# A change to a kernel

A Trainium2 kernel in Tile. Each change is traced through the code before it is run; then its result is given, and at the end why.

## The inputs

From the reference program:

~~~python
D_MODEL = 1024
BATCH = 1
SEQ = 512
DEPTH = 2
N_MIXERS = 2
SSM_GROUP = 16
SSM_GROUPS = D_MODEL // SSM_GROUP
SSM_STATE = 64
DT_MIN = 1e-3
DT_MAX = 1e-1
SSM_C_STD = 0.5
SB_HEADS = 16
SB_HEAD_DIM = D_MODEL // SB_HEADS
Q_BLOCK = 128
FFN_HIDDEN = -(-8 * D_MODEL // (3 * 256)) * 256
DEEPNORM_ALPHA = (2 * DEPTH) ** 0.25
DEEPNORM_BETA = (8 * DEPTH) ** -0.25
LN_EPS = 1e-5
N_SSM_LAYERS = (DEPTH + 1) // 2
N_SB_LAYERS = DEPTH // 2
A_GROUPS = 8
A_GROUP_DIM = 64
A_WIDTH = A_GROUPS * A_GROUP_DIM
A_CHUNK = 128
B_HEADS = 8
B_HEAD_DIM = 64
B_WIDTH = B_HEADS * B_HEAD_DIM
B_BRANCHES = ((128, 1), (512, 4), (2048, 16))
B_BLOCK = 128
C_HEADS = 4
C_DK = 128
C_DV = 256
C_GATE_RANK = 16
C_TAU = 16.0
C_CHUNK = 64
D_FF = 2816
CONV_W = 3
EPS = 1e-6
NEG = -1e30
N_EVEN = (DEPTH + 1) // 2
N_ODD = DEPTH // 2
EVEN_IN = 2 * A_WIDTH + 3 * B_WIDTH
ODD_IN = 2 * C_HEADS * C_DK + 2 * C_HEADS * C_DV + C_GATE_RANK
_drawn_inputs = setup_inputs
def setup_inputs(seed=0):
    out = dict(first_inputs(seed))
    for name, value in second_inputs(seed + 1).items():
        if name != "x":
            out[name + "_2"] = value
    return out
def setup_inputs(seed=0):
    import zlib
    import numpy as np
    out = dict(_drawn_inputs(seed))
    spreads = {}
    factors = {'ssm_a_re': 8.0,
     'ev_a_ln_g_2': 3.069,
     'ev_a_ln_b_2': 8.0,
     'ev_q_g_2': 8.0,
     'ev_k_g_2': 8.0,
     'ffn_conv_b_2': 6.837}
    for name, (base, spread) in spreads.items():
        noise = np.random.default_rng([zlib.crc32(name.encode()), seed]).standard_normal(out[name].shape)
        drawn = base * np.exp(spread * noise) if base else spread * noise
        out[name] = __import__('jax').numpy.asarray(drawn.astype(out[name].dtype))
    for name, factor in factors.items():
        out[name] = (out[name] * factor).astype(out[name].dtype)
    return out
~~~

## The kernel

This version passes the check below. Parts that the changes do not touch are left out, as marked.

~~~python
import math
from contextlib import ExitStack
import numpy as np
import concourse.bass as bass
import concourse.tile as tile
from concourse import mybir
F32 = mybir.dt.float32
F32R = mybir.dt.float32r
BF16 = mybir.dt.bfloat16
I32 = mybir.dt.int32
AF = mybir.ActivationFunctionType
ALU = mybir.AluOpType
AX = mybir.AxisListType
PSUM = bass.MemoryType.PSUM
P = 128
T = 512
NM = 8
HALF = T // 2
FT = 22
FSPLIT = ((0, 8), (8, 7), (15, 7))
PI = math.pi
TWO_PI = 6.283185
ALPHA = 4.0 ** 0.25
PARAMS = ([(f"{n}{j}", NM) for n in ("lmg", "lmb", "lfg", "lfb", "nmg", "nfg") for j in (0, 1)]
          + [(f"cw{j}{k}", FT) for j in (0, 1) for k in range(3)] + [(f"cb{j}", FT) for j in (0, 1)]
          + [("dsk", NM), ("ba", 4), ("hg", 2)])
NPAR = sum(n for _, n in PARAMS)
class Kern:
    def __init__(self, tc, ins, out, ctx):
        self.tc, self.nc, self.i, self.out = tc, tc.nc, ins, out
        self.g = ctx.enter_context(tc.tile_pool(name="glob", bufs=1))
        self.ps = ctx.enter_context(tc.tile_pool(name="psum", bufs=1, space=PSUM))
        self.n = 0
        self.ctx = ctx
        self.ph = None
        self.consts()
    def nm(self, s):
        self.n += 1
        return f"{s}_{self.n}"
    def gt(self, tag, shape, dt=F32, bufs=1):
        return self.g.tile(shape, dt, name=self.nm(tag), tag=tag, bufs=bufs)
    def pt(self, tag, shape=(P, T), dt=F32, bufs=1):
        return self.ph.tile(list(shape), dt, name=self.nm(tag), tag=tag, bufs=bufs)
    def wt(self, tag, dt, bufs):
        return self.w.tile([P, 1024], dt, name=self.nm(tag), tag=tag, bufs=bufs)
    def open_weights(self):
        self.w = self.ctx.enter_context(self.phase("weights"))
    def scr(self, dt=F32):
        return self.gt("scr", [P, T], dt, bufs=7)
    def mm(self):
        return self.ps.tile([P, T], F32, name=self.nm("mm"), tag="mm", bufs=4)
    def aux(self):
        return self.ps.tile([P, T], F32, name=self.nm("aux"), tag="aux", bufs=4)
    def phase(self, name):
        return self.tc.tile_pool(name=name, bufs=1, reuse_waits="tile")
    def consts(self):
        nc = self.nc
        self.ident = self.gt("ident", [P, P])
        nc.gpsimd.memset(self.ident, 0.0)
        nc.gpsimd.affine_select(self.ident, self.ident, pattern=[[-1, P]], compare_op=ALU.not_equal,
                                fill=1.0, base=0, channel_multiplier=1)
        self.identb = self.gt("identb", [P, P], BF16)
        nc.vector.tensor_copy(self.identb, self.ident)
        self.mean = self.gt("mean", [P, 1])
        nc.gpsimd.memset(self.mean, 1.0 / 1024.0)
        self.mean1 = self.gt("mean1", [P, P], F32R)
        nc.gpsimd.memset(self.mean1.bitcast(F32), 1.0 / 128.0)
        self.ones = self.gt("ones", [P, P])
        nc.gpsimd.memset(self.ones, 1.0)
    def load(self, tag, shape, ap, eng=None, pool=None):
        t = (pool or self.g).tile(list(shape), F32, name=self.nm(tag), tag=tag, bufs=1)
        (eng or self.nc.gpsimd).dma_start(t, ap)
        return t
    def preload(self, func, after):
        ins = self.nc.scalar.preload_act_table(func)
        self.tc.add_manual_dep(after.ins, ins.ins.name, mybir.DependencyInfo(
            mybir.DependencyClass.NoSync, mybir.DependencyReason.DATA), reason="table order")
    def weight(self, ap, cols=1024):
        nc = self.nc
        raw = self.wt("wr", F32, 3)
        nc.sync.dma_start(raw[:, :cols], ap)
        hi, lo = self.wt("wh", F32R, 4), self.wt("wl", F32R, 4)
        nc.scalar.activation(hi[:, :cols], raw[:, :cols], AF.Copy)
        nc.vector.tensor_sub(lo[:, :cols], raw[:, :cols], hi[:, :cols])
        return hi, lo
    def split(self, src, hi, lo, eng=None):
        self.nc.scalar.activation(hi, src, AF.Copy)
        self.nc.vector.tensor_sub(lo, src, hi)
    def mm3(self, ps, wts, xh, xl, c0=0, c1=T, first=True, last=True):
        nc = self.nc
        tot = sum(nk for _, _, nk in wts)
        done = 0
        for (wh, wl), k0, nk in wts:
            for j in range(nk):
                k = k0 + j
                s = slice(j * P, (j + 1) * P)
                st = first and done == 0
                done += 1
                en = last and done == tot
                nc.tensor.matmul(ps[:, c0:c1], wh[:, s], xh[k][:, c0:c1], start=st, stop=False)
                nc.tensor.matmul(ps[:, c0:c1], wh[:, s], xl[k][:, c0:c1], start=False, stop=False)
                nc.tensor.matmul(ps[:, c0:c1], wl[:, s], xh[k][:, c0:c1], start=False, stop=en)
    def linear(self, blocks, xh, xl, evict, split_first=0, group=1):
        n = len(blocks)
        i = 0
        if split_first:
            ws = [blocks[j]() for j in range(split_first)]
            pss = [self.mm() for _ in range(split_first)]
            for h in (0, 1):
                for j in range(split_first):
                    self.mm3(pss[j], ws[j], xh, xl, h * HALF, (h + 1) * HALF)
            for j in range(0, split_first, group):
                evict(j, pss[j:j + group])
            i = split_first
        while i < n:
            pss = []
            for j in range(group):
                w = blocks[i + j]()
                ps = self.mm()
                self.mm3(ps, w, xh, xl)
                pss.append(ps)
            evict(i, pss)
            i += group
    def out_linear(self, blocks, xh, xl, kind, g=None, b=None, alpha=1.0, rg=None):
        nc, v = self.nc, self.v
        ln = kind in ("ln", "lnrms")
        rms = kind == "rms"
        acc1 = acc2 = m0 = None
        if ln:
            acc1 = self.gt("acc1", [P, T], bufs=1)
        if ln or rms:
            acc2 = self.gt("acc2", [P, T], bufs=1)
        def stats(m, c):
            if m == 0:
                if ln:
                    nc.scalar.activation(acc1[:, c], v[0][:, c], AF.Copy)
                return nc.scalar.activation(acc2[:, c], v[0][:, c], AF.Square)
            if ln:
                nc.vector.tensor_add(acc1[:, c], acc1[:, c], v[m][:, c])
            sq = self.scr()
            ins = nc.scalar.activation(sq[:, c], v[m][:, c], AF.Square)
            nc.vector.tensor_add(acc2[:, c], acc2[:, c], sq[:, c])
            return ins
        full = slice(0, T)
        for m in range(NM):
# ... lines 146 to 148 left out
            if m < NM - 1:
                ps = self.mm()
                self.mm3(ps, w, xh, xl)
                if ln and m == 0:
                    nc.vector.scalar_tensor_tensor(v[0], v[0], alpha, ps, op0=ALU.mult, op1=ALU.add)
                    vr = self.scr(F32R)
                    nc.scalar.activation(vr, v[0], AF.Copy)
                    pm = self.aux()
                    nc.tensor.matmul(pm, self.mean1, vr, start=True, stop=True)
                    m0 = self.gt("m0", [P, T], bufs=1)
                    nc.scalar.activation(m0, pm, AF.Copy)
                    nc.vector.tensor_sub(v[0], v[0], m0)
                else:
                    nc.vector.tensor_add(v[m], v[m], ps)
                if kind != "none":
# ... lines 164 to 172 left out
            for h in (0, 1):
# ... lines 174 to 183 left out
                if kind == "lnrms":
                    for j in range(NM):
# ... lines 186 to 189 left out
                        nc.scalar.activation(sq[:, c], v[j][:, c], AF.Square)
                        nc.vector.tensor_add(acc2[:, c], acc2[:, c], sq[:, c])
                if kind in ("rms", "lnrms"):
                    self.rms_half(h, acc2, rg, nxh, nxl)
        self.xh, self.xl = nxh, nxl
    def small(self, n=4, dt=F32):
        return self.gt("small", [P, n], dt, bufs=24)
    def rstd(self, var, n):
        nc = self.nc
        yi = self.small(n, I32)
        nc.vector.tensor_scalar(yi, var.bitcast(I32), -0.5, float(0x5F3759DF), op0=ALU.mult, op1=ALU.add)
        y = yi.bitcast(F32)
        for _ in range(3):
            t = self.small(n)
            nc.vector.tensor_mul(t, y, y)
            nc.vector.scalar_tensor_tensor(t, t, -0.5, var, op0=ALU.mult, op1=ALU.mult)
            z = self.small(n)
            nc.vector.scalar_tensor_tensor(z, t, 1.5, y, op0=ALU.add, op1=ALU.mult)
            y = z
        return y
    def colsum(self, accs, h):
        nc = self.nc
        st = self.aux()
        n = 2 * len(accs)
        for a, acc in enumerate(accs):
            for tb in (0, 1):
                k = 2 * a + tb
                t0 = h * HALF + tb * P
                nc.tensor.matmul(st[:, k:k + 1], acc[:, t0:t0 + P], self.mean, start=True, stop=True)
        d = self.small(n)
        nc.vector.tensor_copy(d, st[:, :n])
        return d
    def spread(self, rows):
        nc = self.nc
        bc = self.aux()
        for a, r in enumerate(rows):
            for tb in (0, 1):
                dg = self.gt("diag", [P, P], bufs=4)
                nc.vector.tensor_scalar(dg, self.ident, r[:, tb:tb + 1], None, op0=ALU.mult)
                c0 = a * HALF + tb * P
                nc.tensor.matmul(bc[:, c0:c0 + P], self.ones, dg, start=True, stop=True)
        return [bc[:, a * HALF:(a + 1) * HALF] for a in range(len(rows))]
    def ln_half(self, h, acc1, acc2, g, b, nxh, nxl, rms_next):
        nc, v = self.nc, self.v
        c = slice(h * HALF, (h + 1) * HALF)
# ... lines 235 to 240 left out
        for m in range(NM):
# ... lines 242 to 245 left out
            if not rms_next:
                self.split(v[m][:, c], nxh[m][:, c], nxl[m][:, c])
    def rms_half(self, h, acc2, rg, nxh, nxl):
        nc, v = self.nc, self.v
        c = slice(h * HALF, (h + 1) * HALF)
        q = self.colsum([acc2], h)
        nc.vector.tensor_scalar(q, q, 1e-6, None, op0=ALU.add)
        r = self.rstd(q, 2)
        rb, = self.spread([r])
        for m in range(NM):
            y = self.scr()[:, :HALF]
            nc.vector.scalar_tensor_tensor(y, v[m][:, c], rg[:, m:m + 1], rb, op0=ALU.mult, op1=ALU.mult)
            self.split(y, nxh[m][:, c], nxl[m][:, c])
    def ffn(self, gname, uname, dname, layer, conv=None, **norm):
        nc = self.nc
        with self.phase(f"ffn{self.n}") as self.ph:
            hh = [None] * FT
            hl = [None] * FT
            def block(name, f):
                return lambda: [(self.weight(self.i[name][layer, f]), 0, 8)]
            blocks = [b for f in range(FT) for b in (block(gname, f), block(uname, f))]
            def evict(j, pss):
                f = j // 2
                s = self.scr()
                if conv is None:
                    nc.scalar.activation(s, pss[0], AF.Silu)
                else:
                    cw, cb = conv
                    nc.scalar.activation(s, pss[0], AF.Identity, scale=cw[2][:, f:f + 1], bias=cb[:, f:f + 1])
                    nc.vector.scalar_tensor_tensor(s[:, 1:], pss[0][:, :T - 1], cw[1][:, f:f + 1], s[:, 1:],
                                                   op0=ALU.mult, op1=ALU.add)
                    nc.vector.scalar_tensor_tensor(s[:, 2:], pss[0][:, :T - 2], cw[0][:, f:f + 1], s[:, 2:],
                                                   op0=ALU.mult, op1=ALU.add)
                    nc.scalar.activation(s, s, AF.Silu)
                nc.vector.tensor_mul(s, s, pss[1])
                hh[f] = self.pt("hh", dt=F32R, bufs=FT)
                hl[f] = self.pt("hl", dt=F32R, bufs=FT)
                self.split(s, hh[f], hl[f])
            self.linear(blocks, self.xh, self.xl, evict, split_first=4, group=2)
            def dblock(m):
                return lambda: [(self.weight(self.i[dname][layer, m][:, k0 * P:(k0 + nk) * P], nk * P), k0, nk)
                                for k0, nk in FSPLIT]
            self.out_linear([dblock(m) for m in range(NM)], hh, hl, **norm)
    def simple_blocks(self, name, n):
        return [(lambda m=m: [(self.weight(self.i[name][m]), 0, 8)]) for m in range(n)]
    def vexp(self, x, sp):
        nc = self.nc
        ni, nf, r, p, two = sp(I32), sp(), sp(), sp(), sp()
# ... lines 294 to 312 left out
    def ssm_params(self):
        nc, i = self.nc, self.i
        G = 64
        cnt = [0]
        def sp(dt=F32):
            cnt[0] += 1
            return self.pt(f"sp{cnt[0]}", [P, G], dt)
        V = nc.vector
        raw = self.load("spraw", [P, 3 * G], i["sp"], eng=nc.sync, pool=self.ph)
        ldt, are, aim = (raw[:, k * G:(k + 1) * G] for k in range(3))
        dt, _ = self.vexp(ldt, sp)
# ... lines 324 to 330 left out
        c1 = 6.28125
# ... lines 332 to 341 left out
        sn, sh = sp(), sp()
# ... lines 343 to 352 left out
        pr, pi = self.pr, self.pi
# ... lines 354 to 358 left out
        V.tensor_scalar(cs, cm1, 1.0, None, op0=ALU.add)
# ... lines 360 to 370 left out
        cre, cim, t2 = sp(), sp(), sp()
# ... lines 372 to 374 left out
        V.tensor_mul(cre, cre, den)
        V.tensor_mul(cim, nim, lre)
        V.tensor_mul(t2, nre, aim)
        V.tensor_sub(cim, cim, t2)
        V.tensor_mul(cim, cim, den)
        tmp = [self.pt(f"pt{k}", [P, 8, G]) for k in (0, 1)]
        def cmul(o_r, o_i, ar, ai, br, bi, n):
            bb = lambda x: x[:, None, :].to_broadcast([P, n, G])
            x, y = tmp[0][:, :n], tmp[1][:, :n]
            V.tensor_mul(x, ar, bb(br))
            V.tensor_mul(y, ai, bb(bi))
            V.tensor_sub(o_r, x, y)
            V.tensor_mul(x, ar, bb(bi))
            V.tensor_mul(y, ai, bb(br))
            V.tensor_add(o_i, x, y)
        cmul(pr[:, 2:3], pi[:, 2:3], pr[:, 1:2], pi[:, 1:2], pr[:, 1], pi[:, 1], 1)
        cmul(pr[:, 3:5], pi[:, 3:5], pr[:, 1:3], pi[:, 1:3], pr[:, 2], pi[:, 2], 2)
        cmul(pr[:, 5:9], pi[:, 5:9], pr[:, 1:5], pi[:, 1:5], pr[:, 4], pi[:, 4], 4)
        cmul(self.qr, self.qi, pr[:, 0:8], pi[:, 0:8], cre, cim, 8)
        V.tensor_scalar(self.qi, self.qi, self.sgn, None, op0=ALU.mult)
        V.tensor_scalar(pr[:, 1:9], pr[:, 1:9], self.nsgn, None, op0=ALU.mult)
        V.tensor_scalar(pi[:, 1:9], pi[:, 1:9], -1.0, None, op0=ALU.mult)
        m2 = sp()
        V.tensor_mul(m2, mag, mag)
        V.tensor_mul(m2, m2, m2)
        V.tensor_mul(self.rho, m2, m2)
    def ssm_tables(self, o):
        nc = self.nc
        ph = self.scr()
        v3 = lambda t: t.rearrange("p (g c) -> p g c", c=64)
        nc.vector.tensor_tensor(v3(ph), self.v8[:, 8 * o:8 * o + 8, None].to_broadcast([P, 8, 64]),
                                self.iota[:, None, :].to_broadcast([P, 8, 64]), op=ALU.mult)
        ki = self.scr(I32)
        nc.vector.tensor_copy(ki, ph)
        nc.vector.tensor_sub(ph, ph, ki)
        s, c = self.gt("xl", [P, T], bufs=NM), self.gt("xh", [P, T], bufs=NM)
        nc.scalar.activation(s, ph, AF.Sin, scale=self.sgn2pi)
        nc.scalar.activation(c, ph, AF.Abs)
        nc.scalar.activation(c, c, AF.Sin, scale=-TWO_PI, bias=self.hpi)
        return c, s
    def ssm_mats(self, o, toep, half):
        nc = self.nc
        V = nc.vector
        G8 = slice(8 * o, 8 * o + 8)
        u, bc = self.inp[o]
        b1, b2, c1, c2 = (bc[:, k * P:(k + 1) * P].rearrange("p (g h) -> p g h", h=16) for k in range(4))
        cn = self.pt("cn", [P, 8, 16], bufs=2)
        V.tensor_scalar(cn, c1, self.nsgn, None, op0=ALU.mult)
        def outer(eng, tag, bufs, tab, vec):
            t = self.pt(tag, [P, 1024], bufs=bufs)
            eng.tensor_tensor(t.rearrange("p (g j h) -> p g j h", g=8, j=8),
                              tab.rearrange("p j g -> p g j")[:, :, :, None].to_broadcast([P, 8, 8, 16]),
                              vec[:, :, None, :].to_broadcast([P, 8, 8, 16]), op=ALU.mult)
            return t
        rev = lambda t: t[:, 0:8, G8][:, ::-1]
        m1 = outer(V, "m1", 2, rev(self.qr), b1)
        m2 = outer(V, "m2", 1, rev(self.qi), b2)
        V.tensor_add(m1, m1, m2)
        n1 = outer(nc.gpsimd, "n1", 4, self.pr[:, 1:9, G8], c1)
        n2 = outer(nc.gpsimd, "n2", 1, self.pi[:, 1:9, G8], c2)
        nc.gpsimd.tensor_add(n1, n1, n2)
        gs = lambda t, g: t[:, g * P:(g + 1) * P]
        bt = self.pt("bt", [P, 1024], bufs=3)
        for hf in (0, 1):
            ps = self.mm()
            for g in range(4):
                nc.tensor.transpose(gs(ps, g), gs(m1, 4 * hf + g), self.ident)
            nc.scalar.activation(bt[:, hf * T:(hf + 1) * T], ps, AF.Copy)
        ps = self.aux()
        for g in range(8):
            nc.tensor.matmul(ps[:, 16 * g:16 * g + 16], gs(m1, g), cn[:, g], start=True, stop=True)
        nc.scalar.activation(toep[:, half * P:(half + 1) * P], ps[:, :P], AF.Copy)
        return u, bt, n1
    def ssm_pair(self, q):
        nc = self.nc
        c7 = self.pt("c7", [P, 2 * P], bufs=2)
        mats = [self.ssm_mats(2 * q + k, c7, k) for k in (0, 1)]
        tp = self.toep[q % len(self.toep)]
        for j in range(8):
            n = 16 * (j + 1)
            nc.sync.dma_start(tp[0:n].rearrange("p (g m) -> p g m", g=16)[:, :, 16 * j:16 * j + 16],
                              c7[P - n:P].rearrange("p (g h) -> p g h", g=16))
        for k in (0, 1):
            self.mats[2 * q + k] = (tp[:, k * 1024:(k + 1) * 1024], *mats[k])
    def after(self, ins, prev):
        if prev is not None:
            self.tc.add_manual_dep(ins.ins, prev.ins.name, mybir.DependencyInfo(
                mybir.DependencyClass.NoSync, mybir.DependencyReason.DATA), reason="order on the engine")
        return ins
    def ssm_states(self, o):
        nc = self.nc
        V = nc.vector
        G8 = slice(8 * o, 8 * o + 8)
        tp, u, bt, n12 = self.mats[o]
        co, sn = self.tab[o]
        w = self.aux()
        for g in range(8):
            nc.tensor.matmul(w[:, 64 * g:64 * g + 64], bt[:, g * P:(g + 1) * P], u[:, 64 * g:64 * g + 64],
                             start=True, stop=True)
        a, b = self.scr(), self.scr()
        V.tensor_mul(a, co, w)
        V.tensor_mul(b, sn, w)
        wr = self.aux()
        nc.tensor.matmul(wr, self.ident, a, start=True, stop=False)
        nc.tensor.matmul(wr, self.swap, b, start=False, stop=True)
        dec = self.scr()
        d3 = dec.rearrange("p (g c) -> p g c", c=64)
        nc.scalar.activation(d3, self.rho[:, G8, None].to_broadcast([P, 8, 64]), AF.Copy)
        nc.scalar.activation(d3[:, :, 0:1], self.rho[:, G8, None], AF.Copy, scale=0.0)
        r = self.scr()
        V.tensor_tensor_scan(r, dec, wr, 0.0, op0=ALU.mult, op1=ALU.add)
        a, b = self.scr(), self.scr()
        V.tensor_mul(a, co, r)
        self.dve_last = V.tensor_mul(b, sn, r)
        st = self.aux()
        nc.tensor.matmul(st, self.ident, a, start=True, stop=False)
        self.pe_last = nc.tensor.matmul(st, self.nswap, b, start=False, stop=True)
        ts = self.tst[o % len(self.tst)]
        nc.scalar.activation(ts[:, :, 1:65], st.rearrange("p (g c) -> p g c", c=64), AF.Copy)
    def ssm_out(self, o):
        nc = self.nc
        tp, u, bt, n12 = self.mats[o]
        ts = self.tst[o % len(self.tst)]
        y = self.mm()
        for g in range(8):
            yg = y[:, 64 * g:64 * g + 64]
            gs = slice(g * P, (g + 1) * P)
            ins = nc.tensor.matmul(yg, tp[:, gs], u[:, 64 * g:64 * g + 64], start=True, stop=False)
            if g == 0:
                self.after(ins, self.pe_last)
            nc.tensor.matmul(yg, n12[:, gs], ts[:, g, 0:64], start=False, stop=True)
        yo = self.pt("yo", bufs=2)
        nc.scalar.activation(yo, y, AF.Copy)
        yd = self.dr.tile([P, T], F32, name=self.nm("yd"), tag="yd", bufs=4)
        nc.sync.dma_start(yd, yo)
        yt = self.yt[o] = self.pt("yt", bufs=4)
        for j in range(8):
            nc.sync.dma_start(yt[:, j * 64:(j + 1) * 64],
                              yd[16 * j:16 * j + 16].rearrange("h (g c) -> g h c", g=8))
    def ssm_gelu(self, o):
        nc = self.nc
        nat = lambda t: t.rearrange("p (c j) -> p j c", j=8)
        h = self.scr()
        ins = nc.vector.scalar_tensor_tensor(nat(h), nat(self.v[o]), self.dsk[:, o:o + 1],
                                             self.yt[o].rearrange("p (j c) -> p j c", j=8),
                                             op0=ALU.mult, op1=ALU.add)
        self.after(ins, self.dve_last)
        nc.scalar.activation(h, h, AF.Gelu_apprx_tanh)
        self.xh[o] = self.gt("xh", [P, T], F32R, bufs=8)
        self.xl[o] = self.gt("xl", [P, T], F32R, bufs=8)
        self.split(h, self.xh[o], self.xl[o])
    def ssm(self):
        nc = self.nc
        self.xh, self.xl = [None] * NM, [None] * NM
        with self.phase("ssm") as self.ph, self.tc.tile_pool(name="ssmd", bufs=1, space=bass.MemoryType.DRAM) as self.dr:
            self.sgn = self.pt("sgn", [P, 1])
            self.nsgn = self.pt("nsgn", [P, 1])
            self.hpi = self.pt("hpi", [P, 1])
            self.sgn2pi = self.pt("sgn2pi", [P, 1])
# ... lines 534 to 543 left out
            for name, val in (("swap", 1.0), ("nswap", -1.0)):
                t = self.pt(name, [P, P])
                nc.gpsimd.memset(t, 0.0)
                for base in (64, -64):
                    nc.gpsimd.affine_select(t, t, pattern=[[-1, P]], compare_op=ALU.not_equal, fill=val,
                                            base=base, channel_multiplier=1)
                setattr(self, name, t)
            self.toep = [self.pt(f"toep{k}", [P, 2048]) for k in (0, 1)]
            for t in self.toep:
                nc.gpsimd.memset(t, 0.0)
            self.tst = [self.pt(f"tst{k}", [P, 8, 65]) for k in range(4)]
            for t in self.tst:
                nc.gpsimd.memset(t[:, :, 0:1], 0.0)
            main = self.ph
            for n, sh in (("v8", [P, 64]), ("rho", [P, 64]), ("pr", [P, 9, 64]), ("pi", [P, 9, 64]),
                          ("qr", [P, 8, 64]), ("qi", [P, 8, 64])):
                setattr(self, n, self.pt(n, sh))
            with self.phase("ssmp") as self.ph:
                self.ssm_params()
            self.ph = main
            self.inp = {}
            for o in range(NM):
                u, bc = self.pt("u", bufs=6), self.pt("bc", bufs=4)
                nc.sync.dma_start(u, self.i["U"][:, o * T:(o + 1) * T])
                nc.sync.dma_start(bc, self.i["bc"][o])
                self.inp[o] = (u, bc)
            self.load_params()
            self.load_x(split=False)
            with self.phase("ssmo") as self.ph:
                self.tab, self.mats, self.yt = {}, {}, {}
                steps = {"T": lambda o: self.tab.__setitem__(o, self.ssm_tables(o)), "B": self.ssm_states,
                         "C": self.ssm_out, "D": self.ssm_gelu}
                for st in "T0 A0 T1 B0 A1 T2 T3 C0 B1 A2 D0 C1 B2 A3 D1 C2 B3 D2 C3 D3".split():
                    f, q = st[0], int(st[1])
                    if f == "A":
                        self.ssm_pair(q)
                    else:
                        steps[f](2 * q)
                        steps[f](2 * q + 1)
        self.open_weights()
        with self.phase("glu") as self.ph:
            zh, zl = [None] * NM, [None] * NM
            def evict(j, pss):
                s = self.scr()
                nc.scalar.activation(s, pss[1], AF.Sigmoid)
                nc.vector.tensor_mul(s, s, pss[0])
                m = j // 2
                zh[m] = self.pt("zh", dt=F32R, bufs=NM)
                zl[m] = self.pt("zl", dt=F32R, bufs=NM)
                self.split(s, zh[m], zl[m])
            bl = self.simple_blocks("glu", 16)
            self.linear([b for m in range(NM) for b in (bl[m], bl[m + 8])], self.xh, self.xl, evict, group=2)
            self.out_linear(self.simple_blocks("ssm_wo", NM), zh, zl, "ln", self.lmg[0], self.lmb[0], ALPHA)
    def group(self, blocks, xh, xl, halves=False):
        ws = [b() for b in blocks]
        pss = [self.mm() for _ in ws]
        if halves:
            for h in (0, 1):
                for w, ps in zip(ws, pss):
                    self.mm3(ps, w, xh, xl, h * HALF, (h + 1) * HALF)
        else:
            for w, ps in zip(ws, pss):
                self.mm3(ps, w, xh, xl)
        return pss
    def split_psum(self, ps, tag, bufs, scale=1.0):
        nc = self.nc
        hi = self.pt(tag + "h", dt=F32R, bufs=bufs)
        lo = self.pt(tag + "l", dt=F32R, bufs=bufs)
        nc.scalar.activation(hi, ps, AF.Copy)
        nc.vector.tensor_sub(lo, ps, hi)
        return hi, lo
    def values(self, ps, hi, lo):
        nc = self.nc
        vt = self.scr()
        nc.scalar.activation(vt, ps, AF.Copy)
        tr = self.aux()
        for tb in range(4):
            nc.tensor.transpose(tr[:, tb * P:(tb + 1) * P], vt[:, tb * P:(tb + 1) * P], self.ident)
        src = tr.rearrange("p (t e d) -> p t e d", t=4, e=2)
        dst = lambda t, e: t[:, :, 128 * e:128 * e + 64]
        for e in (0, 1):
            nc.scalar.activation(dst(hi, e), src[:, :, e], AF.Copy)
            nc.vector.tensor_sub(dst(lo, e), src[:, :, e], dst(hi, e))
    def value_tiles(self, n=2):
        res = []
        for k in range(n):
            hl = []
            for nm in ("h", "l"):
                t = self.pt(f"vz{nm}{k}", [P, 4, 192], F32R)
                self.nc.gpsimd.memset(t.bitcast(F32)[:, :, 64:128], 0.0)
                hl.append(t)
            res.append(hl)
        return res
    def transposed(self, w, qb, wt):
        nc = self.nc
        tr = self.aux()
        for j in range(qb + 1):
            nc.tensor.transpose(tr[:, j * P:(j + 1) * P], w[:, j * P:(j + 1) * P], self.ident)
        for j in range(qb + 1):
            h, l = wt[j]
            c = slice((qb - j) * P, (qb - j + 1) * P)
            nc.scalar.activation(h[:, c], tr[:, j * P:(j + 1) * P], AF.Copy)
            nc.vector.tensor_sub(l[:, c], tr[:, j * P:(j + 1) * P], h[:, c])
    def new_wt(self):
        return [[self.pt(f"wt{n}{j}", [P, T - j * P], F32R, bufs=2) for n in ("h", "l")] for j in range(4)]
# ... lines 649 to 651 left out
        last = None
# ... lines 653 to 714 left out
    def token_proj(self, units, xh, xl):
        nc = self.nc
        ws = [self.weight(u) for u in units]
        pss = [self.mm() for _ in range(4)]
        for half in (0, 1):
            for k in range(NM):
                wh, wl = ws[k // 2]
                c = slice((k % 2) * T, (k % 2) * T + T)
                for tb in (2 * half, 2 * half + 1):
# ... lines 724 to 726 left out
                    nc.tensor.matmul(pss[tb], xl[k][:, t], wh[:, c], start=False, stop=k == NM - 1)
        return pss
    def gmlp(self, oh, ol):
        nc, i = self.nc, self.i
        V = nc.vector
        gb = [self.load(n, [P, T], i[n].broadcast_to([P, T]), eng=nc.sync, pool=self.ph) for n in ("ev_ln_g", "ev_ln_b")]
        wr = self.wt("wr", F32, 3)
        nc.sync.dma_start(wr, i["ev_ws"])
        nc.gpsimd.affine_select(wr, wr, pattern=[[0, 8], [1, P]], compare_op=ALU.is_ge, fill=0.0, base=0,
                                channel_multiplier=-1)
        wsh, wsl = self.pt("wsh", [P, 1024], F32R), self.pt("wsl", [P, 1024], F32R)
        self.split(wr, wsh, wsl)
        bs = self.load("bs", [8, P], i["ev_bs"], eng=nc.sync, pool=self.ph)
        bsh, bsl = self.pt("bsh", [8, P], F32R), self.pt("bsl", [8, P], F32R)
# ... lines 741 to 769 left out
        bl = self.simple_blocks("ev_u", 4)
        def evict(a, pss):
            u = self.scr()
            nc.scalar.activation(u, pss[0], AF.Gelu)
            mx = self.aux()
            row = lambda b: b[:, None, :].to_broadcast([8, 4, P])
            nc.tensor.matmul(mx, sel[:, a * P:(a + 1) * P], row(bsh), start=True, stop=False)
            for n in range(4):
                for e in (0, 1):
                    c = slice(64, 192) if e else slice(0, 64)
                    d = mx[0:P if e else 64, n * P:(n + 1) * P]
                    w = slice((2 * a + e) * P, (2 * a + e + 1) * P)
                    nc.tensor.matmul(d, vh[:, a, n, c], wsh[:, w], start=False, stop=False)
                    nc.tensor.matmul(d, vh[:, a, n, c], wsl[:, w], start=False, stop=False)
                    nc.tensor.matmul(d, vl[:, a, n, c], wsh[:, w], start=False, stop=False)
            nc.tensor.matmul(mx, sel[:, a * P:(a + 1) * P], row(bsl), start=False, stop=True)
            V.tensor_mul(u, u, mx)
            oh[a], ol[a] = self.out_pair(u)
        self.linear(bl, self.xh, self.xl, evict)
    def out_pair(self, src):
        h = self.op.tile([P, T], F32R, name=self.nm("oh"), tag="oh", bufs=NM)
        l = self.op.tile([P, T], F32R, name=self.nm("ol"), tag="ol", bufs=NM)
        self.split(src, h, l)
        return h, l
    def dilated_masks(self):
        nc = self.nc
        ps = self.aux()
# ... lines 797 to 816 left out
    def dilated(self, oh, ol):
        nc, i = self.nc, self.i
        V = nc.vector
# ... lines 820 to 883 left out
    def even(self):
        with self.phase("evout") as self.op:
            oh, ol = [None] * NM, [None] * NM
            with self.phase("gmlp") as self.ph:
                self.gmlp(oh, ol)
            with self.phase("dil") as self.ph:
                self.dilated(oh, ol)
            self.out_linear(self.simple_blocks("ev_wo", NM), oh, ol, "rms", rg=self.nfg[0])
# ... lines 892 to 922 left out
        ps = self.mm()
# ... lines 924 to 933 left out
    def gla_head(self, h, pq, pk, vs):
        nc = self.nc
        V = nc.vector
# ... lines 937 to 945 left out
        V.tensor_scalar(la, x, ba, 0.0, op0=ALU.add, op1=ALU.min)
        V.tensor_sub(la, la, l)
        V.tensor_tensor_scan(b, self.reset, la, 0.0, op0=ALU.mult, op1=ALU.add)
# ... lines 949 to 974 left out
        at = self.aux()
# ... lines 976 to 986 left out
        S = None
# ... lines 988 to 990 left out
        for tb in range(4):
# ... lines 992 to 998 left out
            for a in (0, 1):
# ... lines 1000 to 1005 left out
                if n < 7:
# ... lines 1007 to 1011 left out
                    if n == 0:
                        S = self.pt("S", [P, 256], bufs=2)
                        nc.scalar.activation(S, kv, AF.Copy)
                    else:
                        S1 = self.pt("S", [P, 256], bufs=2)
                        V.scalar_tensor_tensor(S1, S, dec[:, n:n + 1], kv, op0=ALU.mult, op1=ALU.add)
                        S = S1
# ... lines 1019 to 1032 left out
    def gla(self):
        nc, i = self.nc, self.i
        with self.phase("gla") as self.ph:
# ... lines 1036 to 1061 left out
            self.out_linear(self.simple_blocks("od_wo", NM), oh, ol, "rms", rg=self.nfg[1])
    def load_x(self, split=True):
        nc = self.nc
        self.v = []
        for m in range(NM):
            t = self.gt("v", [P, T], bufs=NM)
            nc.sync.dma_start(t, self.i["xT"][m * P:(m + 1) * P, :])
            self.v.append(t)
        if split:
            self.xh = [self.gt("xh", [P, T], F32R, bufs=8) for _ in range(NM)]
            self.xl = [self.gt("xl", [P, T], F32R, bufs=8) for _ in range(NM)]
            for m in range(NM):
                self.split(self.v[m], self.xh[m], self.xl[m])
    def rms_only(self, rg):
        acc2 = self.gt("acc2", [P, T], bufs=1)
        self.nc.scalar.activation(acc2, self.v[0], AF.Square)
        for m in range(1, NM):
            sq = self.scr()
            self.nc.scalar.activation(sq, self.v[m], AF.Square)
            self.nc.vector.tensor_add(acc2, acc2, sq)
        for h in (0, 1):
            self.rms_half(h, acc2, rg, self.xh, self.xl)
    def store(self):
        for m in range(NM):
            self.nc.sync.dma_start(self.out[m * P:(m + 1) * P, :], self.v[m])
    def load_params(self):
        t = self.load("par", [P, NPAR], self.i["par"], eng=self.nc.sync)
        col = {}
        c = 0
        for name, n in PARAMS:
            col[name] = t[:, c:c + n]
            c += n
        self.lmg, self.lmb, self.lfg, self.lfb, self.nmg, self.nfg, self.cb = (
            [col[f"{n}{j}"] for j in (0, 1)] for n in ("lmg", "lmb", "lfg", "lfb", "nmg", "nfg", "cb"))
        self.cw = [[col[f"cw{j}{k}"] for k in range(3)] for j in (0, 1)]
        self.dsk, self.ba, self.hg = col["dsk"], col["ba"], col["hg"]
STAGES = ("ssm", "ffn0", "stick", "ffn1", "even", "conv0", "gla", "conv1")
def build(tc, ins, out, stages=STAGES):
    with ExitStack() as ctx:
        k = Kern(tc, ins, out, ctx)
        first = stages[0]
        if first != "ssm":
            k.open_weights()
            k.load_params()
            k.load_x()
        if first in ("even", "conv0", "gla", "conv1"):
            k.rms_only({"even": k.nmg[0], "conv0": k.nfg[0], "gla": k.nmg[1], "conv1": k.nfg[1]}[first])
        for s in stages:
            end = s == stages[-1] and s != "conv1"
# ... lines 1111 to 1123 left out
def tiles(w):
    *lead, kk, n = w.shape
    L = len(lead)
    a = w.reshape(*lead, kk // P, P, n // P, P)
    a = a.transpose(*range(L), L + 2, L + 1, L, L + 3)
    return np.ascontiguousarray(a.reshape(*lead, n // P, P, (kk // P) * P))
def rows(w):
    a = w.reshape(4, 2, P, w.shape[1]).transpose(0, 2, 1, 3)
    return np.ascontiguousarray(a.reshape(4, P, 2 * w.shape[1]))
def cols(v):
    *lead, n = v.shape
    return np.ascontiguousarray(np.swapaxes(v.reshape(*lead, n // P, P), -1, -2))
def layout(inp):
# ... lines 1137 to 1139 left out
    F = 2816
# ... lines 1141 to 1154 left out
    U = i["x"][0].reshape(64, 8, 64, 16).transpose(1, 3, 2, 0)
# ... lines 1156 to 1160 left out
    br, bi = (i[n][0].transpose(1, 0, 2).reshape(64, 1024) for n in ("ssm_b_re", "ssm_b_im"))
    cr, ci = (i[n][0].transpose(2, 0, 1).reshape(64, 1024) for n in ("ssm_c_re", "ssm_c_im"))
    bc = np.stack([two(br, bi), two(bi, br), two(cr, ci), two(ci, cr)]).reshape(4, P, NM, P)
# ... lines 1164 to 1172 left out
    d["ev_qkg"] = np.ascontiguousarray(np.tile(np.stack([i["ev_q_g_2"][0], i["ev_k_g_2"][0]], 1), (2, 1)))
# ... lines 1174 to 1180 left out
    d["glu"] = tiles(i["ssm_w_glu"][0])
    d["ssm_wo"] = tiles(i["ssm_w_out"][0])
    return d
def kernel(**inputs):
# ... lines 1185 to 1188 left out
    for name, a in layout(inputs).items():
        arrays[name + "_dram"] = a
        ins[name] = nc.dram_tensor(name + "_dram", a.shape, mybir.dt.from_np(a.dtype), kind="ExternalInput").ap()
    out = nc.dram_tensor("out_0_dram", (1024, T), F32, kind="ExternalOutput").ap()
# ... lines 1193 to 1197 left out
~~~

## The check

Each version is built for the chip and then run in the instruction-level simulator with its race detector on. The run must end, and the outputs must be finite and agree with the reference within bounds. A version can fail by a data race, a semaphore race, a deadlock, NaN or inf, wrong values, a read of memory that it has not written, or a refusal by the build. The simulator fills memory that was never written with NaN and refuses most reads of bytes that still belong to an earlier tile. Tile gives a tile its slot at its first write; tiles of one tag take their slots in the order in which the code first writes them, while other ready work may be reordered; a deadlock over slots is found when the kernel is built. The race detector takes semaphore waits and drains, with what follows from them, as order. Queue order serves between TensorE's matmuls and transposes, except in the row-tile case below; on another engine it does not order a compute instruction's write after an earlier compute instruction's read, whatever the distance. It also counts as data races, when nothing orders them, two engines on one PSUM bank and 32-partition quadrant, reads included; two matmuls from different row tiles of one tiling mode into one bank and quadrant; and two Pool instructions in which different Q7 cores both read or both write the same 16 partitions, the cores being counted from each operand's start partition. A wait on an engine's compute instruction covers its earlier compute instructions. Most reads of SBUF or PSUM bytes last written under another tensor's name are refused, padding included.

## Change 1, to the kernel above

~~~diff
--- before.py
+++ after.py
@@ -25,11 +25,11 @@
           + [(f"cw{j}{k}", FT) for j in (0, 1) for k in range(3)] + [(f"cb{j}", FT) for j in (0, 1)]
           + [("dsk", NM), ("ba", 4), ("hg", 2)])
 NPAR = sum(n for _, n in PARAMS)
+ORDER = "A0 T0 W0 A1 T1 B0 C0 A2 T2 T3 B1 D0 C1 G0 A3 B2 D1 C2 G1 B3 D2 C3 G2 D3 G3"
 class Kern:
     def __init__(self, tc, ins, out, ctx):
         self.tc, self.nc, self.i, self.out = tc, tc.nc, ins, out
         self.g = ctx.enter_context(tc.tile_pool(name="glob", bufs=1))
-        self.ps = ctx.enter_context(tc.tile_pool(name="psum", bufs=1, space=PSUM))
         self.n = 0
         self.ctx = ctx
         self.ph = None
@@ -43,14 +43,23 @@
         return self.ph.tile(list(shape), dt, name=self.nm(tag), tag=tag, bufs=bufs)
     def wt(self, tag, dt, bufs):
         return self.w.tile([P, 1024], dt, name=self.nm(tag), tag=tag, bufs=bufs)
+    def nt(self, tag, shape, dt=F32, bufs=1):
+        return self.nrm.tile(shape, dt, name=self.nm(tag), tag=tag, bufs=bufs)
     def open_weights(self):
         self.w = self.ctx.enter_context(self.phase("weights"))
+    def open_norms(self):
+        self.nrm = self.ctx.enter_context(self.phase("norms"))
+        self.ps = self.ctx.enter_context(self.psum(4))
     def scr(self, dt=F32):
         return self.gt("scr", [P, T], dt, bufs=7)
     def mm(self):
-        return self.ps.tile([P, T], F32, name=self.nm("mm"), tag="mm", bufs=4)
+        return self.ps.tile([P, T], F32, name=self.nm("mm"), tag="mm", bufs=self.nmm)
     def aux(self):
-        return self.ps.tile([P, T], F32, name=self.nm("aux"), tag="aux", bufs=4)
+        return self.ps.tile([P, T], F32, name=self.nm("aux"), tag="aux", bufs=8 - self.nmm)
+    def psum(self, nmm):
+        self.nmm = nmm
+        self.ps = self.tc.tile_pool(name=self.nm("psum"), bufs=1, space=PSUM, reuse_waits="tile")
+        return self.ps
     def phase(self, name):
         return self.tc.tile_pool(name=name, bufs=1, reuse_waits="tile")
     def consts(self):
@@ -77,7 +86,7 @@
             mybir.DependencyClass.NoSync, mybir.DependencyReason.DATA), reason="table order")
     def weight(self, ap, cols=1024):
         nc = self.nc
-        raw = self.wt("wr", F32, 3)
+        raw = self.wt("wr", F32, 2)
         nc.sync.dma_start(raw[:, :cols], ap)
         hi, lo = self.wt("wh", F32R, 4), self.wt("wl", F32R, 4)
         nc.scalar.activation(hi[:, :cols], raw[:, :cols], AF.Copy)
@@ -127,9 +136,9 @@
         rms = kind == "rms"
         acc1 = acc2 = m0 = None
         if ln:
-            acc1 = self.gt("acc1", [P, T], bufs=1)
+            acc1 = self.nt("acc1", [P, T], bufs=1)
         if ln or rms:
-            acc2 = self.gt("acc2", [P, T], bufs=1)
+            acc2 = self.nt("acc2", [P, T], bufs=1)
         def stats(m, c):
             if m == 0:
                 if ln:
@@ -155,7 +164,7 @@
                     nc.scalar.activation(vr, v[0], AF.Copy)
                     pm = self.aux()
                     nc.tensor.matmul(pm, self.mean1, vr, start=True, stop=True)
-                    m0 = self.gt("m0", [P, T], bufs=1)
+                    m0 = self.nt("m0", [P, T], bufs=1)
                     nc.scalar.activation(m0, pm, AF.Copy)
                     nc.vector.tensor_sub(v[0], v[0], m0)
                 else:
@@ -193,7 +202,7 @@
                     self.rms_half(h, acc2, rg, nxh, nxl)
         self.xh, self.xl = nxh, nxl
     def small(self, n=4, dt=F32):
-        return self.gt("small", [P, n], dt, bufs=24)
+        return self.nt("small", [P, n], dt, bufs=24)
     def rstd(self, var, n):
         nc = self.nc
         yi = self.small(n, I32)
@@ -224,7 +233,7 @@
         bc = self.aux()
         for a, r in enumerate(rows):
             for tb in (0, 1):
-                dg = self.gt("diag", [P, P], bufs=4)
+                dg = self.nt("diag", [P, P], bufs=4)
                 nc.vector.tensor_scalar(dg, self.ident, r[:, tb:tb + 1], None, op0=ALU.mult)
                 c0 = a * HALF + tb * P
                 nc.tensor.matmul(bc[:, c0:c0 + P], self.ones, dg, start=True, stop=True)
@@ -378,22 +387,22 @@
         V.tensor_sub(cim, cim, t2)
         V.tensor_mul(cim, cim, den)
         tmp = [self.pt(f"pt{k}", [P, 8, G]) for k in (0, 1)]
-        def cmul(o_r, o_i, ar, ai, br, bi, n):
+        def cmul(o_r, o_i, ar, ai, br, bi, n, brs=None, bis=None):
             bb = lambda x: x[:, None, :].to_broadcast([P, n, G])
             x, y = tmp[0][:, :n], tmp[1][:, :n]
             V.tensor_mul(x, ar, bb(br))
             V.tensor_mul(y, ai, bb(bi))
             V.tensor_sub(o_r, x, y)
-            V.tensor_mul(x, ar, bb(bi))
-            V.tensor_mul(y, ai, bb(br))
+            V.tensor_mul(x, ar, bb(bi if bis is None else bis))
+            V.tensor_mul(y, ai, bb(br if brs is None else brs))
             V.tensor_add(o_i, x, y)
         cmul(pr[:, 2:3], pi[:, 2:3], pr[:, 1:2], pi[:, 1:2], pr[:, 1], pi[:, 1], 1)
         cmul(pr[:, 3:5], pi[:, 3:5], pr[:, 1:3], pi[:, 1:3], pr[:, 2], pi[:, 2], 2)
         cmul(pr[:, 5:9], pi[:, 5:9], pr[:, 1:5], pi[:, 1:5], pr[:, 4], pi[:, 4], 4)
-        cmul(self.qr, self.qi, pr[:, 0:8], pi[:, 0:8], cre, cim, 8)
-        V.tensor_scalar(self.qi, self.qi, self.sgn, None, op0=ALU.mult)
-        V.tensor_scalar(pr[:, 1:9], pr[:, 1:9], self.nsgn, None, op0=ALU.mult)
-        V.tensor_scalar(pi[:, 1:9], pi[:, 1:9], -1.0, None, op0=ALU.mult)
+        crs, cis = sp(), sp()
+        V.tensor_scalar(crs, cre, self.sgn, None, op0=ALU.mult)
+        V.tensor_scalar(cis, cim, self.sgn, None, op0=ALU.mult)
+        cmul(self.qr, self.qi, pr[:, 0:8], pi[:, 0:8], cre, cim, 8, crs, cis)
         m2 = sp()
         V.tensor_mul(m2, mag, mag)
         V.tensor_mul(m2, m2, m2)
@@ -418,7 +427,7 @@
         G8 = slice(8 * o, 8 * o + 8)
         u, bc = self.inp[o]
         b1, b2, c1, c2 = (bc[:, k * P:(k + 1) * P].rearrange("p (g h) -> p g h", h=16) for k in range(4))
-        cn = self.pt("cn", [P, 8, 16], bufs=2)
+        cn = self.pt("cn", [P, 8, 16], bufs=3)
         V.tensor_scalar(cn, c1, self.nsgn, None, op0=ALU.mult)
         def outer(eng, tag, bufs, tab, vec):
             t = self.pt(tag, [P, 1024], bufs=bufs)
@@ -430,9 +439,9 @@
         m1 = outer(V, "m1", 2, rev(self.qr), b1)
         m2 = outer(V, "m2", 1, rev(self.qi), b2)
         V.tensor_add(m1, m1, m2)
-        n1 = outer(nc.gpsimd, "n1", 4, self.pr[:, 1:9, G8], c1)
+        n1 = outer(nc.gpsimd, "n1", 4, self.pr[:, 1:9, G8], cn)
         n2 = outer(nc.gpsimd, "n2", 1, self.pi[:, 1:9, G8], c2)
-        nc.gpsimd.tensor_add(n1, n1, n2)
+        nc.gpsimd.tensor_sub(n1, n1, n2)
         gs = lambda t, g: t[:, g * P:(g + 1) * P]
         bt = self.pt("bt", [P, 1024], bufs=3)
         for hf in (0, 1):
@@ -471,7 +480,7 @@
         for g in range(8):
             nc.tensor.matmul(w[:, 64 * g:64 * g + 64], bt[:, g * P:(g + 1) * P], u[:, 64 * g:64 * g + 64],
                              start=True, stop=True)
-        a, b = self.scr(), self.scr()
+        a, b = self.pt("sx", bufs=4), self.pt("sx", bufs=4)
         V.tensor_mul(a, co, w)
         V.tensor_mul(b, sn, w)
         wr = self.aux()
@@ -483,12 +492,12 @@
         nc.scalar.activation(d3[:, :, 0:1], self.rho[:, G8, None], AF.Copy, scale=0.0)
         r = self.scr()
         V.tensor_tensor_scan(r, dec, wr, 0.0, op0=ALU.mult, op1=ALU.add)
-        a, b = self.scr(), self.scr()
+        a = self.scr()
         V.tensor_mul(a, co, r)
-        self.dve_last = V.tensor_mul(b, sn, r)
+        self.dve_last = V.tensor_mul(r, sn, r)
         st = self.aux()
         nc.tensor.matmul(st, self.ident, a, start=True, stop=False)
-        self.pe_last = nc.tensor.matmul(st, self.nswap, b, start=False, stop=True)
+        self.pe_last = nc.tensor.matmul(st, self.nswap, r, start=False, stop=True)
         ts = self.tst[o % len(self.tst)]
         nc.scalar.activation(ts[:, :, 1:65], st.rearrange("p (g c) -> p g c", c=64), AF.Copy)
     def ssm_out(self, o):
@@ -503,11 +512,13 @@
             if g == 0:
                 self.after(ins, self.pe_last)
             nc.tensor.matmul(yg, n12[:, gs], ts[:, g, 0:64], start=False, stop=True)
-        yo = self.pt("yo", bufs=2)
+        self.v[o] = self.gt("v", [P, T], bufs=NM)
+        nc.sync.dma_start(self.v[o], self.i["xT"][o * P:(o + 1) * P, :])
+        yo = self.pt("yo", bufs=1)
         nc.scalar.activation(yo, y, AF.Copy)
         yd = self.dr.tile([P, T], F32, name=self.nm("yd"), tag="yd", bufs=4)
         nc.sync.dma_start(yd, yo)
-        yt = self.yt[o] = self.pt("yt", bufs=4)
+        yt = self.yt[o] = self.pt("yt", bufs=2)
         for j in range(8):
             nc.sync.dma_start(yt[:, j * 64:(j + 1) * 64],
                               yd[16 * j:16 * j + 16].rearrange("h (g c) -> g h c", g=8))
@@ -526,7 +537,12 @@
     def ssm(self):
         nc = self.nc
         self.xh, self.xl = [None] * NM, [None] * NM
-        with self.phase("ssm") as self.ph, self.tc.tile_pool(name="ssmd", bufs=1, space=bass.MemoryType.DRAM) as self.dr:
+        self.open_weights()
+        bl = self.simple_blocks("glu", 16)
+        bl = [b for m in range(NM) for b in (bl[m], bl[m + 8])]
+        nfill = 4
+        ssm_psum = self.psum(nfill)
+        with ssm_psum as self.ps, self.phase("ssm") as self.ph, self.tc.tile_pool(name="ssmd", bufs=1, space=bass.MemoryType.DRAM) as self.dr:
             self.sgn = self.pt("sgn", [P, 1])
             self.nsgn = self.pt("nsgn", [P, 1])
             self.hpi = self.pt("hpi", [P, 1])
@@ -548,10 +564,10 @@
                     nc.gpsimd.affine_select(t, t, pattern=[[-1, P]], compare_op=ALU.not_equal, fill=val,
                                             base=base, channel_multiplier=1)
                 setattr(self, name, t)
-            self.toep = [self.pt(f"toep{k}", [P, 2048]) for k in (0, 1)]
+            self.toep = [self.pt(f"toep{k}", [P, 2048]) for k in range(2)]
             for t in self.toep:
                 nc.gpsimd.memset(t, 0.0)
-            self.tst = [self.pt(f"tst{k}", [P, 8, 65]) for k in range(4)]
+            self.tst = [self.pt(f"tst{k}", [P, 8, 65]) for k in range(3)]
             for t in self.tst:
                 nc.gpsimd.memset(t[:, :, 0:1], 0.0)
             main = self.ph
@@ -563,37 +579,53 @@
             self.ph = main
             self.inp = {}
             for o in range(NM):
-                u, bc = self.pt("u", bufs=6), self.pt("bc", bufs=4)
+                u, bc = self.gt("v", [P, T], bufs=NM), self.pt("bc", bufs=3)
                 nc.sync.dma_start(u, self.i["U"][:, o * T:(o + 1) * T])
                 nc.sync.dma_start(bc, self.i["bc"][o])
                 self.inp[o] = (u, bc)
             self.load_params()
-            self.load_x(split=False)
+            self.v = [None] * NM
             with self.phase("ssmo") as self.ph:
                 self.tab, self.mats, self.yt = {}, {}, {}
                 steps = {"T": lambda o: self.tab.__setitem__(o, self.ssm_tables(o)), "B": self.ssm_states,
                          "C": self.ssm_out, "D": self.ssm_gelu}
-                for st in "T0 A0 T1 B0 A1 T2 T3 C0 B1 A2 D0 C1 B2 A3 D1 C2 B3 D2 C3 D3".split():
+                for st in ORDER.split():
                     f, q = st[0], int(st[1])
                     if f == "A":
                         self.ssm_pair(q)
+                    elif f == "W":
+                        fill = [b() for b in bl[:nfill]]
+                        fps = [self.mm() for _ in fill]
+                    elif f == "G":
+                        for k in (2 * q, 2 * q + 1):
+                            for w, ps in zip(fill, fps):
+                                self.mm3(ps, [([x[:, k * P:(k + 1) * P] for x in w[0][0]], k, 1)], self.xh, self.xl,
+                                         first=k == 0, last=k == NM - 1)
                     else:
                         steps[f](2 * q)
                         steps[f](2 * q + 1)
-        self.open_weights()
+                zs = []
+                for j in range(0, nfill, 2):
+                    zs.append(self.scr())
+                    self.glu(zs[-1], fps[j:j + 2])
+        self.open_norms()
         with self.phase("glu") as self.ph:
             zh, zl = [None] * NM, [None] * NM
-            def evict(j, pss):
-                s = self.scr()
-                nc.scalar.activation(s, pss[1], AF.Sigmoid)
-                nc.vector.tensor_mul(s, s, pss[0])
-                m = j // 2
+            def put(m, z):
                 zh[m] = self.pt("zh", dt=F32R, bufs=NM)
                 zl[m] = self.pt("zl", dt=F32R, bufs=NM)
-                self.split(s, zh[m], zl[m])
-            bl = self.simple_blocks("glu", 16)
-            self.linear([b for m in range(NM) for b in (bl[m], bl[m + 8])], self.xh, self.xl, evict, group=2)
+                self.split(z, zh[m], zl[m])
+            def evict(j, pss):
+                z = self.scr()
+                self.glu(z, pss)
+                put((j + nfill) // 2, z)
+            for m, z in enumerate(zs):
+                put(m, z)
+            self.linear(bl[nfill:], self.xh, self.xl, evict, group=2)
             self.out_linear(self.simple_blocks("ssm_wo", NM), zh, zl, "ln", self.lmg[0], self.lmb[0], ALPHA)
+    def glu(self, z, pss):
+        self.nc.scalar.activation(z, pss[1], AF.Sigmoid)
+        self.nc.vector.tensor_mul(z, z, pss[0])
     def group(self, blocks, xh, xl, halves=False):
         ws = [b() for b in blocks]
         pss = [self.mm() for _ in ws]
@@ -730,7 +762,7 @@
         nc, i = self.nc, self.i
         V = nc.vector
         gb = [self.load(n, [P, T], i[n].broadcast_to([P, T]), eng=nc.sync, pool=self.ph) for n in ("ev_ln_g", "ev_ln_b")]
-        wr = self.wt("wr", F32, 3)
+        wr = self.wt("wr", F32, 2)
         nc.sync.dma_start(wr, i["ev_ws"])
         nc.gpsimd.affine_select(wr, wr, pattern=[[0, 8], [1, P]], compare_op=ALU.is_ge, fill=0.0, base=0,
                                 channel_multiplier=-1)
@@ -1073,7 +1105,7 @@
             for m in range(NM):
                 self.split(self.v[m], self.xh[m], self.xl[m])
     def rms_only(self, rg):
-        acc2 = self.gt("acc2", [P, T], bufs=1)
+        acc2 = self.nt("acc2", [P, T], bufs=1)
         self.nc.scalar.activation(acc2, self.v[0], AF.Square)
         for m in range(1, NM):
             sq = self.scr()
@@ -1102,6 +1134,7 @@
         first = stages[0]
         if first != "ssm":
             k.open_weights()
+            k.open_norms()
             k.load_params()
             k.load_x()
         if first in ("even", "conv0", "gla", "conv1"):
~~~

### Trace

1. Hunks in order.
 - `ORDER` replaces the step string and adds `W0` and `G0`..`G3`.
 - The PSUM pool moves from `__init__` to `psum(nmm)`: tag `mm` has `nmm` slots, tag `aux` has `8 - nmm`.
 - `nt`/`open_norms`: `acc1`, `acc2`, `m0`, `small` and `diag` move to pool `norms`.
 - `wr` goes from 3 slots to 2, in `weight` and `gmlp`.
 - `cmul` gains `brs`, `bis`; the in-place sign scaling of `qi`, `pr`, `pi` goes.
 - `cn` gets 3 slots and feeds `n1`; the add of `n2` becomes a subtract.
 - `ssm_states`: new tag `sx` with 4 slots; `r` is overwritten in place.
 - `ssm_out` loads `v[o]`; `yo` 1, `yt` 2.
 - `ssm`: weights open early, `psum(4)`, `tst` 3, `u` under tag `v`, `bc` 3, steps `W` and `G`, then `glu` inside the phase.
 - `build` opens norms for the later starts.

2. Signs. Before, `n1` was (nsgn·pr)·c1 plus (−pi)·c2. Now it is pr·`cn`, with `cn` = nsgn·c1, minus pi·c2. These are equal. `qi` was sgn·(ar·bi + ai·br); now sgn rides in `cis` and `crs`, while `x` and `y` for `o_r` still use the plain factors. Equal again. `crs` and `cis` are written in full before `cmul` reads them.

3. In-place `r`. `V.tensor_mul(a, co, r)` reads `r`, then `V.tensor_mul(r, sn, r)` replaces it element for element. Could the two half streams of a faster Vector mode spoil it? Source and target are identical ranges and the op is a two-tensor product, for which the Trainium skill's Vector page gives no two-port mode. Tile tracks the dependencies, and `nswap` then reads the product. Closed.

4. Tag `v`, 8 slots. Eight `u` tiles come first, then `v[0]`..`v[7]`. `v[0]` needs `u[0]` released; its readers are the matmuls of `ssm_states(0)` and of `ssm_out(0)`, all ahead of the `v[0]` load. For o=4 the same holds in C2, and for o=7 in C3. The DMA fills all of [128, 512] under the new name before `ssm_gelu` reads it. Closed.

5. Other rings.
 - `bc` with 3: the load for o=3 waits for the readers of `bc[0]` in A0, and A0 does not need `bc[3]`.
 - `yt` with 2: D0 precedes C1, D1 precedes C2, D2 precedes C3.
 - `tst` with 3: B1 writes `tst[2]`, `tst[0]` after C0; B3 writes `tst[0]`, `tst[1]` (o=6, 7) after C2.
 - `n1` with 4: A2 follows C0 and A3 follows C1.
 - `bt` with 3: the fourth tile, in A1, needs `bt[0]` free after B0, and B0 reads no `bt` tile of A1.
 - `xh`/`xl`: all eight tables are written by T3, ahead of D0, and for its `xh`/`xl` slots D0 waits only for B0.
 All close.

6. Weights. `W0` takes four `wh` and four `wl` tiles, all the slots, and keeps them to G3. No other `weight` call falls between, because the next ones are in `linear(bl[nfill:])`. `wr` with 2 drains as each pair is made. Closed.

7. SBUF space in the ssm phase, by bytes.
 - Global: xh, xl, v at 16384 each, scr 14336, constants about 1824, par 286·4 = 1144; total 66456.
 - Weights: 10·4096 = 40960.
 - ssm: toep 16384, tst 6240, swaps 1024, v8..qi 9216, bc 6144, small tiles about 384; total 39392.
 - ssmo: cn 1536, m1 8192, m2 4096, n1 16384, n2 4096, bt 12288, c7 2048, sx 8192, yo 2048, yt 4096; total 62976.
 The sum is 209784, against about 208 KiB = 212992 per the Trainium skill's SBUF page. It fits by about 3 KiB on the printed lines; lines 534 to 543 are left out and not guessed.

8. PSUM tag `mm`. `nfill = 4` and `self.psum(nfill)` give `mm` 4 slots and `aux` 4. `fps = [self.mm() for _ in fill]` makes four `mm` tiles. Is any `mm` slot left for the rest of the phase? `tile()` takes no slot, so W0 occupies nothing; the first write is in G0: for k=0, `mm3(... first=k == 0 ...)` writes `fps[0]`..`fps[3]`. From there the four accumulators stay live through G1, G2, G3, and their last readers are `self.glu(zs[-1], fps[j:j + 2])` after the loop.

9. Users of `mm` by step. `ssm_mats` still has `ps = self.mm()` twice per call, so four per `A` step. `ssm_out` still has `y = self.mm()`, two per `C` step. No hunk moves either to `aux`.
 - Ahead of G0 in code: A0, A1, C0, A2, C1. Each tile there is evacuated by an `AF.Copy` and releases, so the ring turns over.
 - At G0: `fps[0..3]` take all 4 slots as earlier tiles release.
 - After G0: A3 asks for `mm` for `bt` of o=6. Occupied: 4 of 4.

10. Could reordering rescue this? Tiles of one tag are first written in code order, so A3's transposes cannot take a slot ahead of `fps`. Even with A3 served, C2 and C3 also follow G0 and need `y` in `mm`. The release of `fps` needs G3; G3 reads `self.xh[6]` and `self.xh[7]`, written by D3; D3 reads `yt` from C3; C3's `y` needs an `mm` slot and the matrices of A3. A3 waits for `fps` to release. The cycle closes: `fps` → G3 → D3 → C3 → A3 → `fps`. It does not hinge on timing.

11. Accumulation flags in G would be sound: each `fps` tile has its own bank, the start flag comes at k=0 and the stop at k=7, so the interleaving of four groups clears nothing of another group. `open_norms` runs only after the ssm PSUM pool has closed, so that pool swap adds no demand for banks inside the phase.

12. Weighing. Signs, `r`, the `v` reuse, the smaller rings and the space total close. The one fault is the `mm` ring: four slots held by four accumulators while A3, C2 and C3, on which those accumulators depend, need slots of the same tag. It is certain on every schedule and appears when slots are assigned at build, ahead of any data. The forecast is a deadlock over PSUM slots.

Verdict before the run: it deadlocks (chance of passing: 4 in 100).

### Result

The version deadlocked.

~~~text
DeadlockException: Deadlock detected!
Tile wh_345_1400 (needed by I-1402, InstActivation from kernel.py::92) is waiting for a slot of tag 'wh' of pool 'weights' (bufs=4); all of that tag's slots are held by wh_113_416, wh_116_422, wh_119_428, wh_122_434.
Tile wr_355_1467 (needed by I-1468, InstDMACopy from kernel.py::90) is waiting for a slot of tag 'wr' of pool 'weights' (bufs=2); all of that tag's slots are held by wr_344_1398, wr_348_1429.
Tile v_290_1104 (needed by I-1105, InstDMACopy from kernel.py::516) is waiting for a slot of tag 'v' of pool 'glob' (bufs=8); all of that tag's slots are held by v_172_614, v_177_646, v_239_867, v_244_899, v_76_294, v_78_298, v_80_302, v_82_306.
Tile mm_255_952 (needed by I-953, InstMatmult from kernel.py::450) is waiting for a slot of tag 'mm' of pool 'psum_6' (bufs=4); all of that tag's slots are held by mm_124_438, mm_125_439, mm_126_440, mm_127_441.
If the tiles on a line above must be live at the same time, raise bufs= for their tag or give some of them another tag.
  line 1226, in kernel: with tile.TileContext(nc) as tc:
~~~

## Trying a fix

Steps 8 to 10 found it: mm_255_952, wanted at line 450 in A3, waits while mm_124 to mm_127, the `fps` accumulators, hold tag `mm` of psum_6 (bufs=4). A repair must keep transient `ssm_mats` and `ssm_out` tiles off `mm`; `aux` has four turning slots.

~~~diff
--- before.py
+++ after.py
@@ -446,5 +446,5 @@
         bt = self.pt("bt", [P, 1024], bufs=3)
         for hf in (0, 1):
-            ps = self.mm()
+            ps = self.aux()
             for g in range(4):
                 nc.tensor.transpose(gs(ps, g), gs(m1, 4 * hf + g), self.ident)
@@ -505,5 +505,5 @@
         tp, u, bt, n12 = self.mats[o]
         ts = self.tst[o % len(self.tst)]
-        y = self.mm()
+        y = self.aux()
         for g in range(8):
             yg = y[:, 64 * g:64 * g + 64]
~~~

Only `fps` then uses `mm` in the phase, so A3, C2 and C3 can run before G3. The tight place is `bt` with 3 slots: in A1 two transpose tiles may hold `aux` until B0 frees `bt[0]`. The Toeplitz tile and B0's `w` fit in the other two slots, and A2 and A3 behave alike. The eight banks are unchanged. The remaining risk is a race, hidden so far by the deadlock. Chance of passing: 85 in 100.

The patched version passed the check.

The run confirms that the cycle is gone and that `aux` with four slots serves the transposes, `y` and the state tiles, in the simulator only, since the patched version was not run on a chip. The patch cures the fault for the check and keeps all four fill accumulators. More transient tiles now share `aux`. The two hunks ran together, so neither is proven alone. The sentence that a repair must keep those tiles off `mm` is too strong: an `mm` slot beyond the four that `fps` holds would also break this cycle, but that split of the eight banks was not run.

## Why change 1 failed

The deciding rule is the check's, that tiles of one tag are first written in code order; and Tile frees a slot only after its tile's last use. An accumulator that waits for work behind it in its own full ring therefore never finishes. Before the change the GLU blocks ran after the ssm phase, so every `mm` tile within the phase was copied out in its own step.

On a chip. The build stops while the instructions are being ordered, so no program exists and nothing reaches a chip.

The trace in hindsight. The forecast was right. Step 10 decided it with the cycle, and step 9 supplied the counts, four `mm` tiles per `A` and two per `C`. The byte total of 209784 recounts, as do the 286 parameter columns.

Step 7 could not see lines 534 to 543. The patched version keeps every SBUF size of the failing one, so its pass settles that the space fits. It also bears out, in the simulator, the signs, the in-place `r`, the `v` reuse, the shrunk rings and the flags of steps 2 to 6 and 11. The trace named no second fault, and the run showed none.

To carry over. When a change keeps tiles live across other steps, in PSUM or in SBUF, list every later user of the same tag that comes before their last reader, and see whether the work that releases them depends on one of those users. If the long-lived tiles fill the tag's slots, such a dependence is a deadlock.
